# A change to a kernel

A Trainium2 kernel in Tile. Each change is traced through the code before it is run; then its result is given, and at the end why.

## The inputs

From the reference program:

~~~python
D_MODEL = 1024
BATCH = 1
SEQ = 512
DEPTH = 2
GRID_W = 64
CTX_LEN = 256
BRANCH = 256
MIX_WIDTH = 4 * BRANCH
CONV_K = 3
ATT_HEADS = 4
ATT_KV_HEADS = 2
HEAD_DIM = 64
ROPE_THETA = 10000.0
Q_BLOCK = 128
HG_HEADS = 4
HG_DK = BRANCH // HG_HEADS
HG_DV = BRANCH // HG_HEADS
HG_CHUNK = 64
FN_GROUPS = 4
FN_DIM = BRANCH // FN_GROUPS
EPS = 1e-6
IN_SPLITS = (256, 256, 256, 256,
             256, 128, 128, 256,
             256, 256, 256, 256, 256,
             256, 256)
IN_COLS = 3584
DEPTH_2 = 1
MEM_LEN = 256
ATTN_HEADS = 8
ATTN_KV_HEADS = 2
ATTN_HEAD_DIM = 64
ATTN_GROUP = ATTN_HEADS // ATTN_KV_HEADS
WINDOW = 128
ATTN_BLOCK = 128
DN_HEADS = 4
DN_HEAD_K = 128
DN_HEAD_V = 128
DN_CONV = 5
DN_CHUNK = 64
N_DIRS = 2
CROSS_HEADS = 4
CROSS_HEAD_DIM = D_MODEL // CROSS_HEADS
D_FF = -(-8 * D_MODEL // (3 * 256)) * 256
ATTN_WIDTH = ATTN_HEADS * ATTN_HEAD_DIM
DN_WIDTH = DN_HEADS * DN_HEAD_V
MIX_WIDTH_2 = ATTN_WIDTH + DN_WIDTH
_drawn_inputs = setup_inputs
def setup_inputs(seed=0):
    out = dict(first_inputs(seed))
    for name, value in second_inputs(seed + 1).items():
        if name != "x":
            out[name + "_2"] = value
    return out
def setup_inputs(seed=0):
    import zlib
    import numpy as np
    out = dict(_drawn_inputs(seed))
    spreads = {}
    factors = {'ctx': 6.41,
     'q_norm_g': 8.0,
     'k_norm_g': 8.0,
     'hgrn_lb': 4.22,
     'hgrn_norm_g': 2.711,
     'g_dn_out_2': 4.08,
     'attn_sink_2': 41.129,
     'g_mix_post_2': 3.407,
     'g_cross_pre_2': 4.478,
     'g_mem_2': 2.889,
     'g_cross_post_2': 12.92,
     'g_ffn_pre_2': 10.842,
     'g_ffn_post_2': 22.671}
    for name, (base, spread) in spreads.items():
        noise = np.random.default_rng([zlib.crc32(name.encode()), seed]).standard_normal(out[name].shape)
        drawn = base * np.exp(spread * noise) if base else spread * noise
        out[name] = __import__('jax').numpy.asarray(drawn.astype(out[name].dtype))
    for name, factor in factors.items():
        out[name] = (out[name] * factor).astype(out[name].dtype)
    return out
~~~

## The kernel

This version passes the check below. Parts that the changes do not touch are left out, as marked.

~~~python
from contextlib import ExitStack
from itertools import chain
import numpy as np
import concourse.bass as bass
import concourse.tile as tile
from concourse import mybir
F32 = mybir.dt.float32
F32R = mybir.dt.float32r
BF16 = mybir.dt.bfloat16
I32 = mybir.dt.int32
AF = mybir.ActivationFunctionType
ALU = mybir.AluOpType
AX = mybir.AxisListType
PSUM = bass.MemoryType.PSUM
DRAM = bass.MemoryType.DRAM
D = 1024
S = 512
CTX = 256
T = S + CTX
# ... lines 20 to 57 left out
        same = (s // (2 * h)) == (u // (2 * h))
        mk[lv, 0] = same & (s % (2 * h) < h) & (u % (2 * h) >= h)
        mk[lv, 1] = same & (s % (2 * h) >= h) & (u % (2 * h) < h)
    same = (s // 8) == (u // 8)
# ... lines 62 to 101 left out
    def tile(self, shape, dt, tag, **kw):
        return self.places[tag].pop(0)()
class K:
    order = ((0, 1), (2, 3))
    korder = (4, 5, 6, 7, 0, 1, 2, 3)
    def __init__(self, tc, I, out, dbg=None):
        self.tc, self.nc, self.I, self.out = tc, tc.nc, I, out
        self.dbg = dbg or (lambda name, ap: None)
        self.pool_lo = False
    def build(self):
        tc = self.tc
        with ExitStack() as es:
            self.cst = es.enter_context(tc.tile_pool(name="cst", bufs=1))
            self.wp = es.enter_context(tc.tile_pool(name="wp", bufs=2))
# ... lines 116 to 120 left out
            self.ps = es.enter_context(tc.tile_pool(name="ps", bufs=2, space=PSUM, reuse_waits="tile"))
            self.part1()
            with tc.tile_pool(name="ps2", bufs=2, space=PSUM, reuse_waits="tile") as self.ps_s:
                self.part2()
    def psum(self, tag, shape, name=None):
        w = int(np.prod(shape[1:]))
        full, bufs = (1024, self.scbufs) if tag == "sc" else (512, 2)
        t = (self.ps if tag in ("mm", "tr") else self.ps_s).tile([128, full], F32, tag=tag, name=name or tag, bufs=bufs)
        v = t[: shape[0], :w]
        if len(shape) == 3:
            v = v.rearrange("p (a b) -> p a b", b=shape[2])
        elif len(shape) == 4:
            v = v.rearrange("p (a b c) -> p a b c", b=shape[2], c=shape[3])
        elif len(shape) == 5:
            v = v.rearrange("p (a b c d) -> p a b c d", b=shape[2], c=shape[3], d=shape[4])
        return v
    def mm3(self, out, ah, al, bh, bl, start, stop):
        mm = self.nc.tensor.matmul
        mm(out, ah, bh, start=start, stop=False)
        mm(out, ah, bl, start=False, stop=False)
        mm(out, al, bh, start=False, stop=stop)
    def split(self, src, hi, lo, eng=None):
        self.nc.scalar.activation(hi, src, AF.Copy)
        (eng or self.nc.vector).tensor_tensor(lo, src, hi.bitcast(F32), ALU.subtract)
    def load_early(self):
        nc, cst, I = self.nc, self.cst, self.I
        early = cst.tile([128, 256], F32, name="early")
        nc.scalar.dma_start(early, I["p_early"])
        self.ident, rows = early[:, :128], early[:, 128:]
        self.mhalf = cst.tile([128, 32], F32, name="mhalf")
        nc.vector.memset(self.mhalf, -0.5)
        cps = self.psum("sm", [128, 128])
# ... lines 153 to 177 left out
    def load_late(self, tp):
        nc, cst, I = self.nc, self.cst, self.I
# ... lines 180 to 185 left out
        cps = self.psum("sm", [128, 128])
# ... lines 187 to 201 left out
    def wraw(self, srcs, kk, cols):
        t = self.wp.tile([128, kk, cols], F32, tag="raw", name="raw", bufs=2)
        for c0, ap in srcs:
            n = int(np.prod(ap.shape[1:]))
            dst = t[:, :, c0:c0 + n]
            if len(ap.shape) == 3:
                for b in range(ap.shape[1]):
                    w = ap.shape[2]
                    self.nc.sync.dma_start(
                        dst[:, :, b * w:(b + 1) * w], ap[:, b, :].rearrange("(k p) c -> p k c", p=128)
                    )
            else:
                self.nc.sync.dma_start(dst, ap.rearrange("(k p) c -> p k c", p=128))
        return t
    def wsplit(self, raw_view):
        shp = list(raw_view.shape)
        cols = int(np.prod(shp[2:]))
        per = 512 // cols if 512 % cols == 0 else 2
        out = []
        for k0 in range(0, shp[1], per):
            n = min(per, shp[1] - k0)
            src = raw_view[:, k0:k0 + n]
            hi, lo = (self.wp.tile([128, 512], F32R, tag=t, name=t, bufs=2 * self.wbufs)[:, :n * cols] for t in ("wh", "wl"))
            f = lambda t: t.rearrange("p (k c) -> p k c", k=n)
            if len(shp) == 4:
                v = lambda t: t.rearrange("p (k a b) -> p k a b", k=n, a=shp[2])
            else:
                v = f
            self.split(src, v(hi), v(lo), self.nc.gpsimd if self.pool_lo else None)
            out += [(f(hi)[:, k], f(lo)[:, k]) for k in range(n)]
        return out
# ... lines 233 to 240 left out
        tr = self.psum("tr", [128, 4, 128])
# ... lines 242 to 253 left out
    def mod_first(self, mp, side):
# ... lines 255 to 258 left out
        def load(k):
            raw = mp.tile([128, 2048], F32, tag="mraw", name="mraw", bufs=5)
# ... lines 261 to 263 left out
        for k in range(8):
            raw = raws[k]
# ... lines 266 to 280 left out
        for _ in side:
# ... lines 282 to 284 left out
    def mod_rest(self):
        nc, w = self.nc, self.I["w_mod"]
        self.gd_ = [self.dr.tile([2, 1024], F32, tag=f"gate{l}", name=f"gate{l}") for l in range(2)]
        def gates(l):
            acc = self.mp.tile([128, 512], F32, tag="macc", name="macc", bufs=2)
            self.mod_rows(acc, l, 2048, 2)
            for k2 in range(4):
                raw = self.wp.tile([128, 2, 1024], F32, tag="raw", name="raw", bufs=2)
# ... lines 293 to 309 left out
        for k in range(8):
            raw = self.wp.tile([128, 2048], F32, tag="raw", name="raw", bufs=2)
# ... lines 312 to 347 left out
                t = pool.tile([128, w], F32, tag="xt", name="xt", bufs=3)
# ... lines 349 to 358 left out
    def lat_gemm(self, us, tags):
        ps = [self.psum(t, [128, 512], "gl") for t in tags]
# ... lines 361 to 376 left out
    def unit_cp(self, srcs, perm=False):
        raw = self.wraw(srcs, 8, 256)
        if not perm:
            return [self.wsplit(raw[:, :, 128 * j:128 * j + 128]) for j in range(2)]
        rv = raw.rearrange("p k (h g d) -> p k g h d", h=2, g=2)
        return [self.wsplit(rv[:, :, g]) for g in range(2)]
# ... lines 383 to 386 left out
    def part1(self):
        tc, nc, I = self.tc, self.nc, self.I
        with ExitStack() as es:
            self.mp = es.enter_context(tc.tile_pool(name="mp", bufs=1))
# ... lines 391 to 402 left out
    def start(self, sp):
        nc, I = self.nc, self.I
        A, B = self.mod_first(sp, self.start_ctx(sp))
        self.xh, self.xl = self.xt_tiles(True)
        sl = slice(S, T)
        for k in range(8):
            t = self.xc[:, k]
            nc.vector.tensor_scalar(t, t, A[:, 1, k:k + 1], B[:, 1, k:k + 1], ALU.mult, ALU.add)
            self.split(t, self.xh[k][:, sl], self.xl[k][:, sl], nc.gpsimd if k % 3 == 1 else None)
        for i0 in (0, 2):
            xs = [self.rowscale(self.xrows[i], sp) for i in (i0, i0 + 1)]
            self.to_xT(xs, (i0, i0 + 1), self.xh, self.xl, A[:, 0], B[:, 0], sp)
    def start_ctx(self, sp):
        nc, I = self.nc, self.I
        self.xc = sp.tile([128, 8, CTX], F32, tag="xc", name="xc", bufs=1)
        xs = []
        for i in range(2):
            h = sp.tile([128, 1024], F32, tag="h", name="h", bufs=6)
            nc.sync.dma_start(h, I["ctx"][0, 128 * i:128 * i + 128, :])
            xs.append(h)
        yield
        for h in xs:
            self.rowscale(h, sp)
        for k in range(8):
            tr = self.psum(("mm", "tr")[k % 2], [128, 256])
            for i in range(2):
                nc.tensor.transpose(tr[:, 128 * i:128 * i + 128], xs[i][:, 128 * k:128 * k + 128], self.ident)
# ... lines 430 to 433 left out
            yield
    def layer(self, l):
        tc, nc, I = self.tc, self.nc, self.I
# ... lines 437 to 442 left out
        n = T if need else S
        with tc.tile_pool(name="yh", bufs=1, reuse_waits="tile") as self.yhp:
            with self.psum_pool(2), tc.tile_pool(name="at", bufs=2, reuse_waits="tile") as ap:
                self.attention(l, w_in, need, ap)
                early = [self.split_y(self.yhp, k, n) for k in self.korder[:3]]
                if l:
                    self.mkp = ap
                    for _ in range(4):
                        next(self.mem)
            with self.psum_pool(), tc.tile_pool(name="ow", bufs=2, reuse_waits="tile") as op:
                self.out_proj(l, need, early, op)
    def split_z(self, z, pr):
        zh, zl = zip(*z)
# ... lines 456 to 462 stand in the diff
        lo = self.mp.tile([128, T], F32R, tag="y", name="yl", bufs=9)
        self.split(self.y[k][:, :n], h, lo[:, :n], self.nc.gpsimd if k % 3 == 2 else None)
        return h, lo
    def gemm_rows(self, ps, yh, yl, wu, i, h, start, stop):
        sl = slice(128 * i, 128 * i + 128)
        for k in range(4):
            self.mm3(ps, yh[4 * h + k][:, sl], yl[4 * h + k][:, sl], *wu[k], start and k == 0, stop and k == 3)
    def out_raw(self, l, c, h):
        nc = self.nc
        w = self.I["w_out"][l][:, 512 * c:512 * c + 512]
        raw = self.wp.tile([128, 4, 512], F32, tag="raw", name="raw", bufs=2)
        if h:
            nc.sync.dma_start(raw[:, 0:2], w[0:256].rearrange("(k p) c -> p k c", p=128))
            for v in range(2):
                nc.sync.dma_start(raw[64 * v:64 * v + 64, 2:4], w[256 + 128 * v:384 + 128 * v].rearrange("(g d) c -> d g c", d=64))
        else:
            nc.sync.dma_start(raw, w[512:1024].rearrange("(k p) c -> p k c", p=128))
        return raw
    def out_proj(self, l, need, early, op):
        nc, I = self.nc, self.I
        gd = self.gd_[l]
        ys = early + [self.split_y(op, k, T if need else S) for k in self.korder[len(early):]]
        yh, yl = zip(*ys)
        gt = []
        for s in range(2 if need else 1):
            g = op.tile([128, 1024], F32, tag="gt", name="gt")
            nc.sync.dma_start(g, gd[s:s + 1, :].to_broadcast([128, 1024]))
            gt.append(g)
        if l:
            fg = op.tile([128, 1024], F32, tag="gt", name="fg")
            nc.sync.dma_start(fg, I["final_g"][None, :].to_broadcast([128, 1024]))
        xh, xl = self.xt_tiles(need)
        units = iter([(c, hf) for _ in range(2) for c in range(2) for hf in range(2)])
        split = lambda: self.wsplit(self.out_raw(l, *u)) if (u := next(units, None)) else None
        w = split()
        for grp in (((4, 5), (0, 1)), ((2, 3),)) if need else (((0, 1),), ((2, 3),)):
            hs, ss = {}, {}
            order = [i for pr in grp for i in pr]
            for i in order:
                h = op.tile([128, 1024], F32, tag="hn", name="hn", bufs=4)
                if l:
                    src = self.hd[0][128 * i:128 * i + 128, :]
                else:
                    src = I["ctx"][0, 128 * (i - 4):128 * (i - 4) + 128, :] if i >= 4 else I["x"][0, 128 * i:128 * i + 128, :]
                nc.sync.dma_start(h, src)
                hs[i] = h
                ss[i] = op.tile([128, 8], F32, tag="ss", name="ss", bufs=6)
            for c in range(2):
                cs = slice(512 * c, 512 * c + 512)
                tags = [("mm", "sm")[n // 2 ^ c] for n in range(4)]
                ps = {i: self.psum(t, [128, 512], "wo") for i, t in zip(order, tags)}
                for hf in range(2):
                    for i in order:
                        self.gemm_rows(ps[i], yh, yl, w, i, hf, hf == 0, hf == 1)
                    w = split()
                for i in order:
                    t = op.tile([128, 512], F32, tag="t", name="t", bufs=3)
                    nc.vector.tensor_tensor(t, ps[i], gt[1 if i >= 4 else 0][:, cs], ALU.mult)
# ... lines 521 to 548 left out
        self.xh, self.xl = xh, xl
    def memkv(self, mk):
        nc, I = self.nc, self.I
# ... lines 552 to 579 left out
        for c in range(4):
            raw = self.wraw([(0, w[:, 1024 + 256 * c:1280 + 256 * c])], 8, 256)
            u = self.wsplit(raw)
            for i in range(2):
                p = self.psum("mm", [128, 256])
                for k in range(8):
                    sl = slice(128 * i, 128 * i + 128)
# ... lines 587 to 591 left out
    def tp_panel(self, src):
        raw = self.wraw([(0, src)], 8, 256)
        w = self.wsplit(raw)
        for i in range(6):
            ps = self.psum("mm", [128, 256], "tp")
            sl = slice(128 * i, 128 * i + 128)
# ... lines 598 to 602 left out
    def hgrn(self, l, w_in, need, hp):
# ... lines 604 to 611 left out
        qs = [None, None]
# ... lines 613 to 662 left out
    def hgrn_pair(self, l, j, kk, lf, q, ivt, need, nt, hp):
# ... lines 664 to 675 left out
        for d in range(2):
            St = hp.tile([128, 64, 24], F32, tag="S", name="S")
# ... lines 678 to 681 left out
            for (c0, n) in ((512, 256), (0, 512)):
                out = need or c0 == 0
                sl = slice(c0, c0 + n)
# ... lines 685 to 805 left out
        on = big[:, :768].rearrange("p (i h v) -> p i h v", i=6, h=2)
# ... lines 807 to 824 left out
    def gate(self, tiles, w, need, perm=False):
# ... lines 826 to 830 left out
    def attention(self, l, w_in, need, ap):
# ... lines 832 to 835 left out
        for i, ps in self.tp_panel(w_in[:, 1280:1536]):
# ... lines 837 to 850 left out
        for g in range(2):
            q2.append(ap.tile([128, T], F32, tag="aq2", name="aq2"))
# ... lines 853 to 855 left out
            if g == 0:
                kT = ap.tile([128, T], F32, tag="P", name="kT", bufs=2)
# ... lines 858 to 878 left out
        kh, qs = [], {}
# ... lines 880 to 887 left out
                t = ap.tile([128, 128 * nq], F32R, tag="qs", name="qs", bufs=4)
# ... lines 889 to 897 left out
        for i in ((4, 5) if need else ()) + (0, 1, 2, 3):
            k0, nk = (0, 6) if i < 4 else (4, 2)
            for g in range(2):
                PTs = []
                for h in range(2):
                    hs = slice(64 * h, 64 * h + 64)
# ... lines 904 to 915 left out
                    P = ap.tile([128, T], F32, tag="P", name="P", bufs=2)
# ... lines 917 to 938 left out
        for _ in other:
            pass
    def fourier_tabs(self, need, ap):
        nc, I = self.nc, self.I
# ... lines 943 to 952 left out
    def fourier(self, l, w_in, need, tabs, ap):
        nc, I = self.nc, self.I
# ... lines 955 to 961 left out
        for j in range(2):
            for (c0, n) in self.segs(need):
# ... lines 964 to 974 left out
                ab = ap.tile([128, 2, 256], F32, tag="fab", name="fab", bufs=1)
# ... lines 976 to 982 left out
                ps = []
# ... lines 984 to 1028 left out
    def part2(self):
        tc, nc, I = self.tc, self.nc, self.I
        with tc.tile_pool(name="mk", bufs=1, reuse_waits="tile") as mk:
# ... lines 1032 to 1035 left out
        with tc.tile_pool(name="yq", bufs=1, reuse_waits="tile") as self.ypool:
            self.order = ((1, 2), (0, 3))
            self.mix(self.ypool)
        with tc.tile_pool(name="co", bufs=8, reuse_waits="tile") as co:
            yh = [co.tile([128, S], F32R, tag="oh", name="oh") for _ in range(8)]
            yl = [co.tile([128, S], F32R, tag="ol", name="ol") for _ in range(8)]
            with tc.tile_pool(name="ca", bufs=2, reuse_waits="tile") as cp:
# ... lines 1043 to 1045 left out
            with tc.tile_pool(name="o3", bufs=2, reuse_waits="tile") as op:
                raw = lambda c, h: self.wraw([(0, w[512 * h:512 * h + 512, 512 * c:512 * c + 512])], 4, 512)
# ... lines 1048 to 1057 left out
    def mix_raw(self, c, h):
        nc = self.nc
        w = self.I["w_out_2"][0][:, 512 * c:512 * c + 512]
        raw = self.wp.tile([128, 4, 512], F32, tag="raw", name="raw", bufs=2)
        if h:
            nc.sync.dma_start(raw, w[512:1024].rearrange("(k p) c -> p k c", p=128))
        else:
            for v in range(2):
                nc.sync.dma_start(raw[64 * v:64 * v + 64], w[256 * v:256 * v + 256].rearrange("(g d) c -> d g c", d=64))
        return raw
    def pair_gemm(self, ys, rawf, halves, alone=False):
        units = iter([(c, hf) for _ in self.order for c in range(2) for hf in halves])
        split = lambda: self.wsplit(rawf(*u)) if (u := next(units, None)) else None
        u = split()
        for n, pr in enumerate(self.order):
            for c in range(2):
                ps = {i: self.psum(("mm", "s")[c], [128, 512], "rg") for i in pr}
                for hf in halves:
                    for j, i in enumerate(pr):
                        self.gemm_rows(ps[i], *ys[n], u, j if alone else i, hf, hf == halves[0], hf == halves[1])
                    u = split()
                yield ps
    def rows_gemm(self, prods, gain, xi, xo, gpre, op):
        nc = self.nc
        g = op.tile([128, 1024], F32, tag="pg", name="pg", bufs=1)
        nc.sync.dma_start(g, gain.to_broadcast([128, 1024]))
        self.xh, self.xl = self.xt_tiles()
        gp = ROWS[gpre]
        for pr in self.order:
# ... lines 1087 to 1093 left out
            for c in range(2):
                ps = next(prods)
                cs = slice(512 * c, 512 * c + 512)
                for i in pr:
                    junk = op.tile([128, 512], F32, tag="junk", name="junk", bufs=2)
                    nc.scalar.activation(junk, ps[i], AF.Square, accum_out=st[i][:, c:c + 1])
                    nc.vector.tensor_tensor(rows[i][:, cs], ps[i], g[:, cs], ALU.mult)
            for i in pr:
                self.post(rows[i], xin[i], st[i], xo, i)
            self.to_xT([xin[i] for i in pr], pr, self.xh, self.xl, self.col[:, gp:gp + 8], None, op)
# ... lines 1104 to 1110 left out
        self.rpow(st[:, 7:8], st[:, 6:7], 1.0 / D, EPS, 1)
        nc.vector.tensor_scalar(x, r, st[:, 7:8], None, ALU.mult)
    def cp512(self, w):
        p = self.psum("mm", [128, 512])
        for k in range(8):
            self.mm3(p, *w[k], self.xh[k], self.xl[k], k == 0, k == 7)
        return p
# ... lines 1118 to 1128 stand in the diff
        self.next_unit = next_unit
# ... lines 1130 to 1192 stand in the diff
    def mix_out(self, wa, dp):
        z = dp.tile([128, 8, 2, 256], F32R, tag="LT", name="z", bufs=1)
        ys = [self.split_z([(z[:, k, 0], z[:, k, 1]) for k in range(8)], self.order[0])]
        prods = self.pair_gemm(ys, self.mix_raw, (1, 0), True)
        first = [next(prods) for _ in range(2)]
        z = [dp.tile([128, 2, 256], F32R, tag=f"cp{g}{h}", name="z") for g in range(2) for h in range(4)]
        ys.append(self.split_z([(t[:, 0], t[:, 1]) for t in z], self.order[1]))
# ... lines 1200 to 1202 left out
            def f():
                if tag not in parts:
                    parts[tag] = dp.tile([128, n, 1024], F32, tag=tag, name="ro", bufs=1)
                return parts[tag][:, j]
            return f
        op = Slots(pg=[new(wa, "rp2", 1024)], junk=[lambda: dp.tile([128, 512], F32, tag="acc", name="junk", bufs=2)] * 8,
                   rows=[new(dp, "M64", 1024), new(dp, "M6", 1024), part("LT", 0, 4), part("LT", 1, 4)],
# ... lines 1210 to 1215 stand in the diff
                p = self.psum("mm", [128, 512])
                for k in range(8):
# ... lines 1218 to 1228 stand in the diff
        pi_ = dp.tile([128, S, 2], I32, tag="LT", name="pos", bufs=1)
        p32 = I["positions_2"].bitcast(I32)
        nc.scalar.dma_start(pi_.rearrange("p s t -> p (s t)"), p32.to_broadcast([128, 2 * S]))
        a = wa.tile([128, S], F32, tag="rt", name="ra", bufs=2)
        n = wa.tile([128, S], F32, tag="rt", name="rn", bufs=2)
        nc.vector.tensor_copy(a, pi_[:, :, 0])
        nc.vector.tensor_scalar(a, a, self.invf[:, 0:1], None, ALU.mult)
        magic = 12582912.0
        nc.vector.tensor_scalar(n, a, float(np.float32(0.5 / np.pi)), magic, ALU.mult, ALU.add)
        nc.vector.tensor_scalar(n, n, -magic, None, ALU.add)
        rest = 2 * np.pi
        for _ in range(4):
            e = np.floor(np.log2(rest)) - 7
            cc = float(np.floor(rest / 2.0 ** e) * 2.0 ** e)
            rest -= cc
            nc.vector.scalar_tensor_tensor(a, n, -cc, a, ALU.mult, ALU.add)
        lim = 3.1415925
        nc.vector.tensor_scalar(a, a, lim, -lim, ALU.min, ALU.max)
        nc.scalar.activation(self.rp2[:, 1], a, AF.Sin, scale=self.invf[:, 1:2])
        nc.vector.tensor_scalar(n, a, -1.0, None, ALU.mult)
        nc.vector.tensor_tensor(a, a, n, ALU.max)
        nc.vector.tensor_scalar(a, a, -1.0, float(np.float32(np.pi / 2)), ALU.mult, ALU.add)
        nc.scalar.activation(self.rp2[:, 0], a, AF.Sin)
    def rotate(self, x, wa):
        nc = self.nc
        t = wa.tile([128, S], F32, tag="rt", name="rt", bufs=2)
        for a in range(4):
            b = a ^ 1
            nc.scalar.dma_start(t[32 * a:32 * a + 32], x[32 * b:32 * b + 32])
        nc.vector.tensor_tensor(t, t, self.rp2[:, 1], ALU.mult)
        nc.vector.tensor_tensor(x, x, self.rp2[:, 0], ALU.mult)
        nc.vector.tensor_tensor(x, x, t, ALU.add)
    def window_split(self, aq, ak):
        nc = self.nc
        half = [slice(0, 64), slice(64, 128)]
        kx = [self.xp.tile([128, S], F32R, tag="xl", name="kx") for _ in range(3)]
        qx = {}
        for n in range(2):
            a, b = half[n], half[1 - n]
            nc.scalar.activation(kx[n][a], ak[a], AF.Copy)
            nc.vector.tensor_copy(kx[n][b], kx[n][a].bitcast(F32))
            nc.vector.tensor_tensor(kx[2][a], ak[a], kx[n][a].bitcast(F32), ALU.subtract)
        for g in range(4):
            for n in range(2):
                a, b = half[n], half[1 - n]
                qx[g, n] = t = self.xp.tile([128, S], F32R, tag="xh", name="qx")
                nc.scalar.activation(t[a], aq[g][a], AF.Copy)
                nc.vector.tensor_tensor(t[b], aq[g][a], t[a].bitcast(F32), ALU.subtract)
        return qx, kx
    def window(self, qx, kx, V, wa):
        nc = self.nc
        nsk = wa.tile([128, 8], F32, tag="nsk", name="nsk", bufs=1)
        nc.vector.tensor_scalar(nsk, self.bc[:, 16:24], -1.0, None, ALU.mult)
        for i in (1, 2, 0, 3):
            b0, b1 = max(0, i - 1), min(3, i + 1)
            nk = b1 - b0 + 1
            for g in range(4):
                PTs = []
                for n in range(2):
                    hs = slice(64 * n, 64 * n + 64)
                    hd = 4 * n + g
                    s_ = self.psum("s", [128, 128 * nk])
                    masks = [(0, 0)] * (b0 < i) + [(nk - 1, 1)] * (b1 > i)
                    qi = qx[g, n][:, 128 * i:128 * i + 128]
                    ks = slice(128 * b0, 128 * b0 + 128 * nk)
                    nc.tensor.matmul(s_, qi, kx[n][:, ks], start=True, stop=False)
                    nc.tensor.matmul(s_, qi[hs], kx[2][hs, ks], start=False, stop=not masks)
                    for mi, (kb, m) in enumerate(masks):
                        nc.tensor.matmul(s_[:, 128 * kb:128 * kb + 128], self.identb, self.wmask[:, m],
                                         start=False, stop=mi == len(masks) - 1)
                    st = wa.tile([128, 8], F32, tag="st", name="st", bufs=8)
                    nc.vector.tensor_reduce(st[:, 0:1], s_, AX.X, ALU.max)
                    nc.vector.tensor_scalar(st[:, 1:2], st[:, 0:1], -0.125, nsk[:, hd:hd + 1], ALU.mult, ALU.min)
                    P = wa.tile([128, 512], F32, tag="aq", name="P", bufs=4)[:, :128 * nk]
                    nc.scalar.activation(P, s_, AF.Exp, scale=0.125, bias=st[:, 1:2], accum_out=st[:, 2:3])
                    nc.scalar.activation(st[:, 3:4], self.bc[:, 16 + hd:17 + hd], AF.Exp, bias=st[:, 1:2])
                    nc.vector.tensor_tensor(st[:, 4:5], st[:, 2:3], st[:, 3:4], ALU.add)
                    nc.vector.reciprocal(st[:, 5:6], st[:, 4:5])
                    nc.vector.tensor_scalar(P, P, st[:, 5:6], None, ALU.mult)
                    tr = self.psum("tr", [128, 128 * nk])
                    for ii in range(nk):
                        nc.tensor.transpose(tr[:, 128 * ii:128 * ii + 128], P[:, 128 * ii:128 * ii + 128], self.ident)
                    PT = wa.tile([128, 384], F32, tag="PT", name="PT", bufs=4)[:, :128 * nk]
                    nc.scalar.activation(PT, tr, AF.Copy)
                    PTs.append(PT)
                o = self.psum("tr", [128, 128])
                for n in range(2):
                    hs = slice(64 * n, 64 * n + 64)
                    for kb in range(nk):
                        nc.tensor.matmul(o[hs], V[:, b0 + kb, hs], PTs[n][:, 128 * kb:128 * kb + 128],
                                         start=(kb == 0), stop=(kb == nk - 1))
                nc.scalar.activation(self.y[g][:, 128 * i:128 * i + 128], o, AF.Copy)
                yield
    def dn_gates(self, ab, dp):
        nc = self.nc
        f = lambda nm: dp.tile([128, 32], F32, tag=nm, name=nm)
        v3 = lambda t: t.rearrange("p (e i) -> p e i", i=4)
        x, e, t, r, g = f("dx"), f("de_"), f("dt"), f("drr"), f("dg")
        self.beta, self.gc, self.E = f("beta"), f("gc"), f("E")
        nc.scalar.activation(self.beta, ab[:, 8:16].rearrange("p e i -> p (e i)"), AF.Sigmoid)
        nc.vector.tensor_tensor(v3(x), ab[:, 0:8], self.bc[:, 8:16, None].to_broadcast([128, 8, 4]), ALU.add)
        nc.vector.tensor_scalar(t, x, -1.0, None, ALU.mult)
        nc.vector.tensor_tensor(t, x, t, ALU.min)
        nc.scalar.activation(e, t, AF.Exp)
        nc.vector.tensor_scalar(t, e, 2.0, None, ALU.add)
        nc.vector.reciprocal(t, t)
        nc.vector.tensor_tensor(e, e, t, ALU.mult)
        nc.vector.tensor_tensor(t, e, e, ALU.mult)
        nc.vector.tensor_scalar(r, t, 1.0 / 17, 1.0 / 15, ALU.mult, ALU.add)
        for k in (13, 11, 9, 7, 5, 3, 1):
            nc.vector.tensor_tensor(r, r, t, ALU.mult)
            nc.vector.tensor_scalar(r, r, 1.0 / k, None, ALU.add)
        nc.vector.tensor_tensor(r, r, e, ALU.mult)
        nc.vector.tensor_scalar(x, x, 0.0, None, ALU.max)
        nc.vector.scalar_tensor_tensor(x, r, 2.0, x, ALU.mult, ALU.add)
        al = dp.tile([128, 8], F32, tag="al", name="al")
        nc.scalar.activation(al, self.bc[:, 0:8], AF.Exp)
        nc.vector.scalar_tensor_tensor(v3(g), v3(x), -1.0, al[:, :, None].to_broadcast([128, 8, 4]), ALU.mult, ALU.mult)
        cs = self.psum("sm", [128, 2, 16])
        for d in range(2):
            nc.tensor.matmul(cs[:, d], self.tri[:, d], g[:, 16 * d:16 * d + 16], start=True, stop=True)
        nc.vector.tensor_copy(self.gc, cs.rearrange("p d e -> p (d e)"))
        nc.scalar.activation(self.E, self.gc, AF.Exp)
        tr = self.psum("sm", [32, 128])
        nc.tensor.transpose(tr, self.gc, self.ident)
        gr = dp.tile([32, 128], F32, tag="gr", name="gr")
        nc.vector.tensor_copy(gr, tr)
# ... lines 1356 to 1372 stand in the diff
                    pad = dp.tile([128, 516], F32, tag="pad", name="pad", bufs=2)
                    nc.gpsimd.memset(pad[:, 0:2], 0.0)
                    nc.gpsimd.memset(pad[:, 514:516], 0.0)
                    ps = self.cp512(u)
                    if hh:
                        self.next_unit()
                    nc.scalar.activation(pad[:, 2:514], ps, AF.Copy)
                    acc = dp.tile([128, S], F32, tag="acc", name="acc", bufs=2)
                    for t in (2, 0, 1, 3, 4):
                        cw = self.col2[:, 12 * t + a:12 * t + a + 1]
                        if t == 2:
                            nc.scalar.activation(acc, ps, AF.Copy, scale=cw)
                        else:
                            nc.vector.scalar_tensor_tensor(acc, pad[:, t:t + 512], cw, acc, ALU.mult, ALU.add)
                    if grp == 2:
                        x = acc
                    else:
                        x = dp.tile([128, S], F32, tag=f"cp{grp}{h}", name="cp")
                    nc.scalar.activation(x, acc, AF.Silu)
                    if grp:
# ... lines 1393 to 1413 stand in the diff
                    else:
                        sq = dp.tile([128, S], F32, tag="acc", name="sq", bufs=2)
                        nc.scalar.activation(sq, x, AF.Square)
                        sp = self.psum("sm", [128, 4])
                        for i in range(4):
                            nc.tensor.matmul(sp[:, i:i + 1], sq[:, 128 * i:128 * i + 128], self.tri[:, 0, 127:128],
# ... lines 1420 to 1429 stand in the diff
        r0 = 16 * d + 4 * h
        for j, t in enumerate(gb):
            nc.sync.dma_start(t, self.gd[r0 + 2 * j:r0 + 2 * j + 2, :].rearrange("i t -> (i t)")[None, :].to_broadcast([128, 256]))
        return gb
    def decay(self, h, d, gb):
        nc = self.nc
        out = [gb[i // 2][:, 128 * (i % 2):128 * (i % 2) + 128] for i in range(4)]
        r0 = 16 * d + 4 * h
        last = 127 if d == 0 else 0
        for j, t in enumerate(gb):
            nc.vector.tensor_copy(self.glb[:, r0 + 2 * j:r0 + 2 * j + 2], t[:, last::128])
# ... lines 1441 to 1444 left out
    def dn_lower(self, k, Ds, dp):
        nc = self.nc
        ud = self.dr.tile([32, 4096], F32, tag="ud", name="ud")
        nd = self.dr.tile([32, 4096], F32, tag="nd", name="nd")
        rows = lambda t: t.rearrange("e (p t) -> p e t", t=32)
        blocks = lambda t: t.rearrange("e (a c) -> (e a) c", a=4)
        Lc = dp.tile([128, 2, 4, 4, 32], F32, tag="M64", name="Lc")
# ... lines 1452 to 1457 stand in the diff
                sl = slice(128 * i, 128 * i + 128)
                nc.tensor.matmul(G[:, i], k[h][:, sl], k[h][:, sl], start=True, stop=True)
            for d in range(2):
                self.decay(h, d, Ds[h, d])
                for i in range(4):
                    nc.vector.scalar_tensor_tensor(LT[:, d, i], G[:, i], self.bs[:, d, 4 * h + i:4 * h + i + 1], Ds[h, d][i // 2][:, 128 * (i % 2):128 * (i % 2) + 128],
                                                   ALU.mult, ALU.mult)
            l1 = l1s[:, h]
            for a in range(4):
                qs = slice(32 * a, 32 * a + 32)
                nc.scalar.activation(Lc[qs, 0, h], LT[qs, 0, :, qs], AF.Copy, scale=-1.0)
                nc.scalar.activation(l1[qs].rearrange("p (i t) -> p i t", i=4), LT[qs, 1, :, qs], AF.Copy, scale=-1.0)
            nc.vector.transpose(Lc[:, 1, h].rearrange("p i t -> p (i t)"), l1)
        nc.sync.dma_start(rows(ud), Lc.rearrange("p d h i t -> p (d h i) t"))
        U = dp.tile([128, 1056], F32, tag="M64", name="U")
        nc.sync.dma_start(U[:, :1024], blocks(ud))
        nc.vector.memset(U[:, 0:1024:33], 1.0)
        V = U.rearrange("p (b r) -> p b r", r=528)[:, :, :512].rearrange("p b (s t) -> p b s t", t=32)
        for i in range(1, 16):
            tmp = dp.tile([128, 512], F32, tag="X2", name="tmp")[:, :2 * i * i].rearrange("p (b j k) -> p b j k", b=2, j=i)
            nc.vector.tensor_tensor(tmp, V[:, :, 0:i, 0:i], V[:, :, 0:i, i:i + 1].rearrange("p b k o -> p b o k")
                                    .to_broadcast([128, 2, i, i]), ALU.mult)
            nc.vector.tensor_reduce(V[:, :, 0:i, i:i + 1].rearrange("p b j o -> p b (j o)"), tmp, AX.X, ALU.add)
        W = U[:, :1024].rearrange("p (s t) -> p s t", t=32)
        X = dp.tile([128, 16, 16], F32, tag="gb", name="X")
        for j in range(0, 16, 2):
            tmp = dp.tile([128, 512], F32, tag="X2", name="tmp")[:, :32 * (16 - j)].rearrange("p (s t k) -> p s t k", s=2, t=16)
            nc.vector.tensor_tensor(tmp, W[:, j:j + 2, j:16][:, :, None, :].to_broadcast([128, 2, 16, 16 - j]),
                                    W[:, j:16, 16:32].rearrange("p k t -> p t k")[:, None].to_broadcast([128, 2, 16, 16 - j]), ALU.mult)
            nc.vector.tensor_reduce(X[:, j:j + 2], tmp, AX.X, ALU.add)
        for j in range(0, 16, 2):
            tmp = dp.tile([128, 512], F32, tag="X2", name="tmp")[:, :32 * (j + 2)].rearrange("p (s t k) -> p s t k", s=16, t=2)
            nc.vector.tensor_tensor(tmp, X[:, :, :j + 2][:, :, None, :].to_broadcast([128, 16, 2, j + 2]),
                                    W[:, 16:18 + j, 16 + j:18 + j].rearrange("p k t -> p t k")[:, None].to_broadcast([128, 16, 2, j + 2]), ALU.mult)
            nc.vector.tensor_reduce(W[:, :16, 16 + j:18 + j], tmp, AX.X, ALU.add)
        nc.sync.dma_start(blocks(nd), U[:, :1024])
        C = dp.tile([128, 2, 16, 32], F32, tag="M64", name="C")
        nc.sync.dma_start(C.rearrange("p d u t -> p (d u) t"), rows(nd))
        return LTa, C
    def dn_qk(self, q, k, AT):
        nc = self.nc
        for h in range(4):
            QK = self.psum("sm", [128, 4, 128])
            for i in range(4):
                sl = slice(128 * i, 128 * i + 128)
                nc.tensor.matmul(QK[:, i], k[h][:, sl], q[h][:, sl], start=True, stop=True)
            for d in range(2):
                for j, t in enumerate(AT[h, d]):
                    nc.vector.tensor_tensor(t, t, QK[:, 2 * j:2 * j + 2].rearrange("p i t -> p (i t)"), ALU.mult)
            yield
    def dn_solve(self, q, k, kT, vT, MTa, AT, dp):
        nc = self.nc
        MT = {(d, h): MTa[:, d, 4 * h:4 * h + 4] for d in range(2) for h in range(4)}
        glb = self.glb
        gl = dp.tile([128, 32], F32, tag="gl", name="gl")
        nc.scalar.activation(gl, glb, AF.Exp)
# ... lines 1514 to 1516 left out
        bs = self.bs.rearrange("p d e -> p (d e)")
        nE = dp.tile([128, 32], F32, tag="nE", name="nE")
        nc.vector.tensor_scalar(nE, self.E, -1.0, None, ALU.mult)
        o = dp.tile([128, 2, S], F32, tag="M6", name="o")
        o = [o[:, 0], o[:, 1], dp.tile([128, S], F32, tag="X2", name="o2"), self.ypool.tile([128, S], F32, tag="y", name="o3", bufs=9)]
        o = [t.rearrange("p (h v) -> p h v", h=4) for t in o]
        Sd = dp.tile([128, 2, 4, 128], F32, tag="M64", name="S")
# ... lines 1524 to 1539 left out
                    rt = dp.tile([128, 4, 128], F32, tag="pad", name="r0", bufs=2)
# ... lines 1541 to 1607 left out
        tr = self.psum("sm", [128, 4, 128])
# ... lines 1609 to 1613 left out
    def dn_inverse(self, LT, C, dp):
# ... lines 1615 to 1617 left out
        mm = nc.tensor.matmul
        M0 = dp.tile([128, S], F32, tag="pad", name="M0", bufs=2).rearrange("p (u t) -> p u t", t=32)
# ... lines 1620 to 1622 left out
        M64 = dp.tile([128, 16, 64], F32, tag="M6", name="M6")
# ... lines 1624 to 1634 left out
        X = dp.tile([128, 512], F32, tag="X2", name="X").rearrange("p (u t) -> p u t", t=32)
# ... lines 1636 to 1650 left out
        X2 = dp.tile([128, 16, 64], F32, tag="M64", name="X2")
# ... lines 1652 to 1667 left out
    def cross(self, cp, yh, yl):
        nc, I = self.nc, self.I
# ... lines 1670 to 1681 left out
        for h in range(4):
            PT = cp.tile([128, 2, 512], F32, tag="PT", name="PT", bufs=2)
            for i in range(4):
# ... lines 1685 to 1690 left out
                P = cp.tile([128, 256], F32, tag="P", name="P", bufs=3)
# ... lines 1692 to 1703 left out
    def ffn(self):
        tc, nc, I = self.tc, self.nc, self.I
# ... lines 1706 to 1708 left out
        with tc.tile_pool(name="fa", bufs=1, reuse_waits="tile") as fa:
            ah = [fa.tile([128, S], F32R, tag=f"ah{j}", name="ah") for j in range(nf)]
            al = [fa.tile([128, S], F32R, tag=f"al{j}", name="al") for j in range(nf)]
            with tc.tile_pool(name="ft", bufs=2, reuse_waits="tile") as ft:
# ... lines 1713 to 1720 left out
            with tc.tile_pool(name="fo", bufs=1, reuse_waits="tile") as fo:
# ... lines 1722 to 1728 left out
                for c in range(2):
                    cs = slice(512 * c, 512 * c + 512)
                    ps = [self.psum(("mm", "s", "tr", "sm")[2 * c + i // 2], [128, 512]) for i in range(4)]
                    for k0 in range(0, nf, 4):
                        kk = min(4, nf - k0)
                        raw = self.wraw([(0, wd[128 * k0:128 * (k0 + kk), cs])], kk, 512)
                        u = self.wsplit(raw)
                        for i in range(4):
                            sl = slice(128 * i, 128 * i + 128)
# ... lines 1738 to 1790 left out
~~~

## The check

Each version is built for the chip and then run in the instruction-level simulator with its race detector on. The run must end, and the outputs must be finite and agree with the reference within bounds. A version can fail by a data race, a semaphore race, a deadlock, NaN or inf, wrong values, a read of memory that it has not written, or a refusal by the build. The simulator fills memory that was never written with NaN and refuses most reads of bytes that still belong to an earlier tile. Tile gives a tile its slot at its first write; tiles of one tag take their slots in the order in which the code first writes them, while other ready work may be reordered; a deadlock over slots is found when the kernel is built.

## Change 1, to the kernel above

~~~diff
--- before.py
+++ after.py
@@ -456,7 +456,7 @@
         for k in (4, 5, 6, 7, 0, 1, 2, 3):
             src = pair(self.y[k], pr)
             v = (lambda t: t) if len(src.shape) == 2 else (lambda t: t.rearrange("p (a c) -> p a c", c=128))
-            self.split(src, v(zh[k]), v(zl[k]))
+            self.split(src, v(zh[k]), v(zl[k]), self.nc.gpsimd if k % 2 else None)
         return zh, zl
     def split_y(self, pool, k, n):
         h = pool.tile([128, n], F32R, tag="yh", name="yh", bufs=8 - 3 if pool is not self.yhp else 3)
@@ -1118,11 +1118,9 @@
     def mix(self, yp):
         tc, nc, I = self.tc, self.nc, self.I
         w = I["w_in_2"][0]
-        units = iter([lambda c=c: self.unit_cp([(0, w[:, c:c + 256])]) for c in range(1280, 2304, 256)]
-                     + [lambda c=c: self.unit_cp([(0, w[:, c:c + 256])]) for c in (768, 1024)]
-                     + [lambda: [self.wsplit(self.wraw([(0, w[:, 512:640])], 8, 128))]]
+        units = iter([lambda c=c: self.unit_cp([(0, w[:, c:c + 256])]) for c in (1280, 2304, 1536, 1792, 2048, 768, 1024)]
                      + [lambda c=c: self.unit_cp([(0, w[:, c:c + 128]), (128, w[:, c + 256:c + 384])], True) for c in (0, 128)]
-                     + [lambda c=c: self.unit_cp([(0, w[:, c:c + 256])]) for c in (2304, 2560)])
+                     + [lambda: self.unit_cp([(0, w[:, 2560:2816])])])
         self.ahead = []
         def next_unit():
             self.ahead.append(next(units, lambda: None)())
@@ -1130,63 +1128,78 @@
         self.y = [yp.tile([128, S], F32, tag="y", name="y", bufs=9) for k in range(8)]
         with tc.tile_pool(name="wa", bufs=2, reuse_waits="tile") as wa, \
                 tc.tile_pool(name="dn", bufs=1, reuse_waits="tile") as dp:
-            raw = self.wraw([(0, w[:, 640:768]), (128, w[:, 2816:2832])], 8, 144)
-            u = self.wsplit(raw)
-            V = wa.tile([128, 4, 128], F32, tag="V", name="V", bufs=1)
-            ab = dp.tile([128, 16, 4], F32, tag="ab", name="ab")
-            for i in range(4):
-                ps = self.psum("mm", [128, 144])
-                sl = slice(128 * i, 128 * i + 128)
+            next_unit()
+            Ds = {}
+            ak = wa.tile([128, S], F32, tag="ak", name="ak", bufs=1)
+            def panel():
+                raw = self.wraw([(0, w[:, 640:768]), (128, w[:, 2816:2832])], 8, 144), self.wraw([(0, w[:, 512:640])], 8, 128)
+                u = []
                 for k in range(8):
-                    self.mm3(ps, self.xh[k][:, sl], self.xl[k][:, sl], *u[k], k == 0, k == 7)
-                if i == 3:
-                    next_unit()
-                nc.scalar.activation(V[:, i, :], ps[:, 0:128], AF.Copy)
-                nc.vector.tensor_copy(ab[:, :, i], ps[:, 128:144])
-            self.dn_gates(ab, dp)
-            self.glb = dp.tile([128, 32], F32, tag="glb", name="glb")
-            Ds = {(h, d): self.decay_rows(h, d) for h in range(4) for d in range(2)}
-            self.rope2(wa, dp)
+                    t = dp.tile([128, 2, 272], F32R, tag=f"cp{k // 4}{k % 4}", name="u")
+                    self.split(raw[0][:, k], t[:, 0, 0:144], t[:, 1, 0:144])
+                    self.split(raw[1][:, k], t[:, 0, 144:], t[:, 1, 144:])
+                    u.append((t[:, 0], t[:, 1]))
+                akt = dp.tile([128, 4, 128], F32, tag="X2", name="akt")
+                self.V = V = wa.tile([128, 4, 128], F32, tag="V", name="V", bufs=1)
+                ab = dp.tile([128, 16, 4], F32, tag="ab", name="ab")
+                for i in range(4):
+                    ps = self.psum("mm", [128, 272])
+                    sl = slice(128 * i, 128 * i + 128)
+                    for k in range(8):
+                        self.mm3(ps, self.xh[k][:, sl], self.xl[k][:, sl], *u[k], k == 0, k == 7)
+                    nc.scalar.activation(V[:, i, :], ps[:, 0:128], AF.Copy)
+                    nc.vector.tensor_copy(ab[:, :, i], ps[:, 128:144])
+                    nc.scalar.activation(akt[:, i], ps[:, 144:], AF.Copy)
+                self.dn_gates(ab, dp)
+                self.glb = dp.tile([128, 32], F32, tag="glb", name="glb")
+                Ds.update({(h, d): self.decay_rows(h, d) for h in range(4) for d in range(2)})
+                self.rope2(wa, dp)
+                tr = self.psum("tr", [128, 512])
+                for i in range(4):
+                    nc.tensor.transpose(tr[:, 128 * i:128 * i + 128], akt[:, i], self.ident)
+                nc.scalar.activation(ak, tr, AF.Copy)
+                self.rotate(ak, wa)
             ss = dp.tile([128, 2, 16], F32, tag="ss", name="ss")
             self.pool_lo = True
-            k, kT = self.dn_proj(1, ss, dp)
+            gates = self.dn_out_gates()
+            k, kT = [], dp.tile([128, 4, 4, 128], F32, tag="tp1", name="tp")
+            for _ in self.dn_proj(1, k, kT, ss, dp):
+                if len(k) == 2:
+                    panel()
+                    for _ in range(4):
+                        next(gates)
             cv = self.dn_lower(k, Ds, dp)
-            _, vT = self.dn_proj(2, ss, dp)
-            dq, _ = self.dn_proj(0, ss, dp)
+            dq, vT = [], []
+            for _ in self.dn_proj(2, None, vT, ss, dp):
+                pass
+            for _ in self.dn_proj(0, dq, None, ss, dp):
+                pass
             side = self.dn_qk(dq, k, Ds)
-            u, = self.ahead.pop()
-            ak = wa.tile([128, S], F32, tag="ak", name="ak", bufs=1)
-            p = self.cp512(u)
-            next_unit()
-            nc.scalar.activation(ak, p, AF.Copy)
-            self.rotate(ak, wa)
-            next(side)
             aq = []
-            for g2 in range(2):
-                for u in self.ahead.pop():
-                    q = wa.tile([128, S], F32, tag="aq", name="aq", bufs=4)
-                    p = self.cp512(u)
-                    if len(aq) % 2:
-                        next_unit()
-                    nc.scalar.activation(q, p, AF.Copy)
-                    self.rotate(q, wa)
-                    aq.append(q)
-                    next(side, None)
-            gates = self.dn_out_gates()
-            for n, _ in zip((2, 2, 2, 2, 0, 0, 0, 0), self.dn_inverse(*cv, dp)):
+            qs = self.window_q(aq, wa)
+            for _ in range(3):
+                next(qs)
+                next(qs)
+                next(side, None)
+            for _ in side:
+                pass
+            for n, _ in zip((1,1,0,0,0,0,0,0), self.dn_inverse(*cv, dp)):
                 for _ in range(n):
+                    next(qs, None)
+            for _ in qs:
+                pass
+            self.pool_lo = False
+            solve = self.dn_solve(dq, k, kT, vT, cv[0], Ds, dp)
+            for _ in range(0):
+                next(solve)
+            win = iter(())
+            for n, _ in enumerate(solve):
+                for _ in range(2 if n in (0,1,) else 0):
                     next(gates, None)
-            solve = self.dn_solve(dq, k, kT, vT, cv[0], Ds, dp)
-            for _ in range(4):
-                next(gates, None)
-                next(solve)
-            for _ in gates:
-                pass
-            win = self.window(*self.window_split(aq, ak), V, wa)
-            for _ in range(0):
-                next(win)
-            for _ in solve:
-                next(win, None)
+                if n == 1:
+                    win = self.window(*self.window_split(aq, ak), self.V, wa)
+                for _ in range(1 if n < 12 else 1):
+                    next(win, None)
             for _ in win:
                 pass
             self.mix_out(wa, dp)
@@ -1210,6 +1223,21 @@
                    px=[part("tp1", 0, 2), part("tp1", 1, 2), part("LT", 2, 4), part("LT", 3, 4)],
                    pst=[lambda: dp.tile([128, 8], F32, tag="pst", name="pst", bufs=4)] * 4)
         self.rows_gemm(chain(first, prods), self.I["g_mix_post_2"], 0, 1, "g_cross_pre_2", op)
+    def window_q(self, aq, wa):
+        for g2 in range(2):
+            for n, u in enumerate(self.ahead.pop()):
+                q = wa.tile([128, S], F32, tag="aq", name="aq", bufs=4)
+                p = self.psum("mm", [128, 512])
+                for k in range(8):
+                    self.mm3(p, *u[k], self.xh[k], self.xl[k], k == 0, k == 7)
+                    if k == 3:
+                        yield
+                if n:
+                    self.next_unit()
+                self.nc.scalar.activation(q, p, AF.Copy)
+                self.rotate(q, wa)
+                aq.append(q)
+                yield
     def dn_out_gates(self):
         for h2 in range(2):
             for hh, u in enumerate(self.ahead.pop()):
@@ -1218,11 +1246,10 @@
                     self.mm3(p, *u[k], self.xh[k], self.xl[k], k == 0, k == 7)
                     if k % 4 == 4 - 1 and k < 7:
                         yield
-                if hh and not h2:
+                if hh:
                     self.next_unit()
                 self.nc.scalar.activation(self.y[4 + 2 * h2 + hh], p, AF.Silu)
                 yield
-        self.pool_lo = False
     def rope2(self, wa, dp):
         nc, I = self.nc, self.I
         self.rp2 = wa.tile([128, 2, S], F32, tag="rp2", name="rp2", bufs=1)
@@ -1356,17 +1383,16 @@
         self.gd = self.dr.tile([32, 128], F32, tag="gd", name="gd")
         nc.sync.dma_start(self.gd, gr)
         self.dbg("gc", self.gc)
-    def dn_proj(self, grp, ss, dp):
-        nc = self.nc
-        cps, tps = [], []
+    def dn_proj(self, grp, cps, tps, ss, dp):
+        nc = self.nc
         if grp == 1:
             self.ri = dp.tile([128, 16], F32, tag="ri", name="ri")
             self.bs = dp.tile([128, 2, 16], F32, tag="bs", name="bs")
-            xts = dp.tile([128, 4, 4, 128], F32, tag="tp1", name="tp")
+            self.e = dp.tile([128, 16], F32, tag="sse", name="sse")
             half = dp.tile([128, 4], F32, tag="half", name="half")
             nc.vector.memset(half, 0.5)
-        if True:
-            for h2 in range(2):
+        for h2 in range(2):
+            if True:
                 for hh, u in enumerate(self.ahead.pop()):
                     h = 2 * h2 + hh
                     a = 4 * grp + h
@@ -1393,21 +1419,18 @@
                         tr = self.psum("sm", [128, 4, 128])
                         for i in range(4):
                             nc.tensor.transpose(tr[:, i], x[:, 128 * i:128 * i + 128], self.ident)
-                        xt = xts[:, h] if grp == 1 else dp.tile([128, 4, 128], F32, tag=f"tp{grp}{h}", name="tp")
+                        xt = tps[:, h] if grp == 1 else dp.tile([128, 4, 128], F32, tag=f"tp{grp}{h}", name="tp")
                     if grp == 1:
                         nc.vector.tensor_copy(xt, tr)
                         sq = dp.tile([128, 4, 128], F32, tag="acc", name="sq", bufs=2)
                         nc.scalar.activation(sq, tr, AF.Square)
                         nc.vector.tensor_reduce(ss[:, 0, 4 * h:4 * h + 4], sq, AX.X, ALU.add)
                         cps.append(x)
-                        tps = xts
                         hs = slice(4 * h, 4 * h + 4)
-                        e = dp.tile([128, 4], F32, tag="sse", name="sse", bufs=2)
+                        e = self.e[:, hs]
                         nc.vector.tensor_scalar(e, ss[:, 0, hs], EPS, None, ALU.add)
                         nc.gpsimd.tensor_tensor(self.ri[:, hs], e, half, ALU.pow)
                         nc.vector.reciprocal(e, e)
-                        nc.vector.tensor_tensor(self.bs[:, :, hs], e[:, None].to_broadcast([128, 2, 4]),
-                                                self.beta.rearrange("p (d e) -> p d e", d=2)[:, :, hs], ALU.mult)
                     elif grp == 2:
                         nc.vector.tensor_tensor(xt, tr, self.ri[:, 4 * h:4 * h + 4, None].to_broadcast([128, 4, 128]), ALU.mult)
                         tps.append(xt)
@@ -1420,10 +1443,10 @@
                                              start=True, stop=True)
                         nc.vector.tensor_copy(ss[:, 1, 4 * h:4 * h + 4], sp)
                         cps.append(x)
+            yield
         if grp == 0:
             self.rq = dp.tile([128, 16], F32, tag="rq", name="rq")
             self.rpow(self.rq, ss[:, 1], 128.0, 128.0 * EPS, 16)
-        return cps, tps
     def decay_rows(self, h, d):
         nc = self.nc
         gb = [self.xp.tile([128, CTX], F32, tag=("ch", "cl")[d], name="gb") for _ in range(2)]
@@ -1452,6 +1475,9 @@
         l1s = dp.tile([128, 4, 128], F32, tag="M6", name="l1")
         LTa = dp.tile([128, 2, 16, 128], F32, tag="LT", name="LT", bufs=1)
         for h in range(4):
+            hs = slice(4 * h, 4 * h + 4)
+            nc.vector.tensor_tensor(self.bs[:, :, hs], self.e[:, None, hs].to_broadcast([128, 2, 4]),
+                                    self.beta.rearrange("p (d e) -> p d e", d=2)[:, :, hs], ALU.mult)
             LT = LTa[:, :, 4 * h:4 * h + 4]
             G = self.psum("s", [128, 4, 128])
             for i in range(4):
~~~

### Trace

1. Hunks in order.
 - `split_z`: odd `k` sends the subtraction to `nc.gpsimd`; operands are `self.y[k]`, `zh[k]`, `zl[k]`.
 - `mix` units: new column order 1280, 2304, 1536, 1792, 2048, 768, 1024, then the two permuted query units, then 2560. The 512:640 unit is gone.
 - `mix` body: `panel()` runs inside the key projection. It uses two `raw` tiles, eight `u` tiles `[128, 2, 272]` in `dp` under tags `cp{k // 4}{k % 4}`, `akt` under `X2`, then `V`, `ab`, `dn_gates`, `Ds`, `rope2`, a `tr` bank and `ak`. The loops over `gates`, `qs`, `solve` and `win` are rearranged.
 - `window_q`: new generator, one `mm` bank and one `aq` tile per query.
 - `dn_out_gates`: calls `next_unit` for both halves; the `pool_lo` reset moves to `mix`.
 - `dn_proj`: becomes a generator filling lists passed in, with `self.e` as one `[128, 16]` tile; the `bs` product leaves.
 - `dn_lower`: takes in the `bs` product.

2. `split_z` on GpSimd. The pooled subtraction reads `src` and `hi.bitcast(F32)` and writes `lo`. `self.y[k]` comes from `yp.tile(...)`, and the z tiles come from `dp.tile(...)`; all are SBUF. The Trainium skill's PSUM page bars GpSimd only from PSUM, and no PSUM operand appears. This hunk closes.

3. Does the unit order meet its consumers? `self.ahead` is popped from its end, so its length matters.
 - Opening `next_unit()`: [1280].
 - `dn_proj(1)`, first half: pops 1280; at `hh` = 1 it appends 2304.
 - Four `next(gates)`: yields come at k = 3 and after the Silu, so two per `hh`. The fourth call runs `next_unit`, giving [1536], after 2304 was popped.
 - Second half of the keys: pops 1536, appends 1792.
 - `dn_proj(2)`: 1792, 2048, leaving [768]. `dn_proj(0)`: 768, 1024, leaving the first query unit.
 - `window_q`: two query units, leaving [2560].
 - `gates`, second half: pops 2560 and appends None, which nobody pops.
 The order agrees, with 1280 and 1536 for the keys and 2304 and 2560 for the gates.

4. When does `panel()` run? In `dn_proj` the `yield` stands at the level of the body of `for h2 in range(2):`, after the `hh` loop. After the first trip `cps` (which is `k` in `mix`) holds h = 0 and h = 1, so `len(k) == 2` holds and the panel starts. At the second yield the length is 4 and the branch is skipped. One run, as intended.

5. Which `dp` slots are occupied at that moment? For `grp` = 1 the projection executes `x = dp.tile([128, S], F32, tag=f"cp{grp}{h}", name="cp")`, so the tags are cp10 for h = 0 and cp11 for h = 1. Both tiles have been written by `nc.scalar.activation(x, acc, AF.Silu)` and kept by `cps.append(x)`. The pool is `tc.tile_pool(name="dn", bufs=1, ...)` and the call gives no `bufs`, so each tag has one slot.

6. The panel's eight tiles by hand, from `t = dp.tile([128, 2, 272], F32R, tag=f"cp{k // 4}{k % 4}", name="u")`:
 - k = 0 to 3: cp00, cp01, cp02, cp03. The query tiles of `grp` = 0 come later, so these are free.
 - k = 4: cp10, held by the key tile of head 0.
 - k = 5: cp11, held by the key tile of head 1.
 - k = 6, 7: cp12, cp13, needed by heads 2 and 3 only after the yield, so free.
 Question: can the key tiles of heads 0 and 1 be released before `u[4]` and `u[5]` are first written?

7. Remaining readers of those key tiles in program order: `dn_lower(k, Ds, dp)` with `nc.tensor.matmul(G[:, i], k[h][:, sl], k[h][:, sl], ...)`, and `dn_qk(dq, k, Ds)` with `nc.tensor.matmul(QK[:, i], k[h][:, sl], q[h][:, sl], ...)`. A release depends on all accessors, so cp10 cannot pass to `u[4]` until QK of head 0 has run.

8. Could the scheduler pull QK of head 0 ahead of the panel, so that the wait dissolves? Follow what QK needs. `QK = self.psum("sm", [128, 4, 128])` takes a bank of tag `sm`. `dn_gates`, called in the panel, earlier first-writes `cs = self.psum("sm", [128, 2, 16])` through `nc.tensor.matmul(cs[:, d], self.tri[:, d], g[...])`. Tiles of one tag are first written in code order, so QK's bank comes after `cs`. Going back: `g` needs `x`, `x` needs `ab[:, 0:8]`, and `ab` is copied from `ps`. That `ps` is accumulated by `self.mm3(ps, ..., *u[k], k == 0, k == 7)` over k = 0 to 7, including `u[4]`.

9. The cycle is therefore: `u[4]` waits for cp10; cp10 waits for QK of head 0; QK waits behind `cs` in tag `sm`; `cs` waits for `ab`; `ab` waits for `u[4]`. Every edge comes from a printed line, and no reordering breaks it. `u[5]` closes the same ring through cp11. The finding stands: a slot deadlock, visible at build.

10. Remaining places, briefly. `raw`: the panel holds two of `bufs=2`, with no other raw tile requested until both are split; closes. `ps` is 272 columns of fp32, 1088 bytes, within one 2 KiB bank; closes. The cp tags grow from 2048 to 2176 bytes, 1 KiB over eight tags; small.

11. `self.e` and `bs`. `e = self.e[:, hs]` is finished by `nc.vector.reciprocal(e, e)` for all four heads before `dn_lower`, and `self.beta` is written in `dn_gates`. The product in `dn_lower` precedes its use as `self.bs[:, d, 4 * h + i...]` for the same h. Closes.

12. `window_split` takes `xh` and `xl` tiles. At n = 1 the third and fourth solve-time gate steps come first in the loop body, so 2560's reads of `self.xh` are already issued. Closes. During `dn_inverse`, the first `next(qs)` leaves an `mm` bank open across one step; the inverse's bank use is left out, so this stays unsettled and does not carry the verdict.

13. Weighing. The ring of step 9 is certain on every schedule and is met at the build, before any value exists. The open `mm` bank is only possible and comes later. Forecast: the build finds instructions waiting on each other over the cp10 and cp11 slots.

Verdict before the run: it deadlocks (chance of passing: 3 in 100).

### Result

The version deadlocked.

~~~text
DeadlockException: Deadlock detected!
Tile ro_13195 (needed by I-13196, InstDMACopy from kernel.py::1083) is waiting for a slot of tag 'rp2' of pool 'wa' (bufs=1); all of that tag's slots are held by rp2_10376.
Tile ro_13213 (needed by I-13214, InstDMACopy from kernel.py::1090) is waiting for a slot of tag 'tp1' of pool 'dn' (bufs=1); all of that tag's slots are held by tp_10012.
Tile u_10159 (needed by I-10160, InstActivation from kernel.py::143) is waiting for a slot of tag 'cp10' of pool 'dn' (bufs=1); all of that tag's slots are held by cp_10053.
Tile raw_10460 (needed by I-10461, InstDMACopy from kernel.py::214) is waiting for a slot of tag 'raw' (without tag= or offset=, a tile's tag is its name) of pool 'wp' (bufs=2); all of that tag's slots are held by raw_10134, raw_10137.
Tile mm_10238 (needed by I-10239, InstMatmult from kernel.py::139) is waiting for a slot of tag 'mm' (without tag= or offset=, a tile's tag is its name) of pool 'ps' (bufs=2); all of that tag's slots are held by mm_10182, mm_10210.
Tile pad_10857 (needed by I-10858, InstMemset from kernel.py::1400) is waiting for a slot of tag 'pad' (without tag= or offset=, a tile's tag is its name) of pool 'dn' (bufs=2); all of that tag's slots are held by pad_10479, pad_10528.
Tile u_10164 (needed by I-10165, InstActivation from kernel.py::143) is waiting for a slot of tag 'cp11' of pool 'dn' (bufs=1); all of that tag's slots are held by cp_10120.
If the tiles on a line above must be live at the same time, raise bufs= for their tag or give some of them another tag.
  line 1813, in kernel: with tile.TileContext(nc) as tc:
~~~

## Why change 1 failed

Another version passed the same check. Against the failing version:

~~~diff
--- before.py
+++ after.py
@@ -1135,7 +1135,7 @@
                 raw = self.wraw([(0, w[:, 640:768]), (128, w[:, 2816:2832])], 8, 144), self.wraw([(0, w[:, 512:640])], 8, 128)
                 u = []
                 for k in range(8):
-                    t = dp.tile([128, 2, 272], F32R, tag=f"cp{k // 4}{k % 4}", name="u")
+                    t = dp.tile([128, 2, 272], F32R, tag=("M64", "M6", "cp00", "cp01", "cp02", "cp03", "cp12", "cp13")[k], name="u")
                     self.split(raw[0][:, k], t[:, 0, 0:144], t[:, 1, 0:144])
                     self.split(raw[1][:, k], t[:, 0, 144:], t[:, 1, 144:])
                     u.append((t[:, 0], t[:, 1]))
~~~

The message's decisive lines are `u_10159` waiting for tag `cp10`, held by `cp_10053`, and `u_10164` waiting for `cp11`, held by `cp_10120`.

The projection's `x = dp.tile([128, S], F32, tag=f"cp{grp}{h}", name="cp")` puts key heads 0 and 1 in these tags, and `cps.append(x)` keeps them. Pool `dn` has `bufs=1`. After the first yield, `panel()` asks for eight tiles with `tag=f"cp{k // 4}{k % 4}"`; k = 4 and 5 give cp10 and cp11.

The keys are still to be read by the `G` and `QK` matmuls. `QK` takes tag `sm`, whose tile `cs` of `dn_gates` is written earlier in code order. `cs` needs `ab`, and `ab` needs a sum over all eight `u` tiles, so the wait closes on itself. The deciding rule, that a tag's tiles are first written in code order and a slot frees after all its accessors, is the stated Tile rule; the held slots come from the message.

The `raw`, `mm`, `pad`, `rp2` and `tp1` lines likely follow from the stalled panel.

The repair's tag tuple replaces cp10 and cp11 with M64 and M6, which `dn_lower` first writes later. It cures the cycle.

On a chip. The build stops while the instructions are being ordered, so no program exists and nothing reaches a chip.

The trace in hindsight. Steps 6 to 9 decided it: they name cp10 and cp11 as held by the keys of heads 0 and 1 and follow the ring through `QK`, `cs` and `ab`. The message prints both slots, though not the ring itself.

Recounted: 2 × 272 × 4 is 2176 bytes against 2048, so eight tags grow by 1 KiB; the fourth `next(gates)` does call `next_unit`.

Step 7 lists readers from printed lines; `dn_solve` also receives `k`, and its reads are left out. Step 12 left open the `mm` bank held across a `dn_inverse` step, resting on left-out lines. The passing version keeps that loop, so the doubt closes for the check.

To carry over. When new tiles borrow tags by a computed name in a `bufs=1` pool, expand every name and check which are held at that point by tiles whose later readers depend on the new tiles' results.
